# A change to a kernel

A Trainium2 kernel in raw Bass. Each change is traced through the code before it is run; then its result is given, and at the end why.

## The inputs

From the reference program:

~~~python
D_MODEL = 1024
BATCH = 1
SEQ = 128
DEPTH = 4
DEC_BATCH = 1
DEC_SEQ = 128
PAST_LEN = 128
GRID_W = 64
N_MIXERS = 4
N_LAYERS_FOURIER = (DEPTH + 3) // 4
N_LAYERS_NA = (DEPTH + 2) // 4
N_LAYERS_GMLP = (DEPTH + 1) // 4
N_LAYERS_SSD = DEPTH // 4
N_MOD = 6
EPS = 1e-6
NEG_INF = -1e30
FNET_GROUPS = 8
FNET_GROUP_DIM = D_MODEL // FNET_GROUPS
NA_HEADS = 16
NA_HEAD_DIM = D_MODEL // NA_HEADS
NA_WIN_ROWS_MAX = 8
NA_WIN_COLS = 16
NA_COL_BLOCK = 16
NA_COL_BAND = NA_COL_BLOCK + NA_WIN_COLS
CTX_Q_BLOCK = 128
GMLP_CHUNK = 128
GMLP_DFF = 2 * D_MODEL
GMLP_GROUPS = 8
GMLP_GROUP_DIM = GMLP_DFF // GMLP_GROUPS
SSD_D_INNER = 2 * D_MODEL
SSD_HEAD_DIM = 64
SSD_HEADS = SSD_D_INNER // SSD_HEAD_DIM
SSD_GROUPS = 8
SSD_STATE = 128
SSD_CONV = 4
SSD_CHUNK = 128
SSD_CONV_DIM = SSD_D_INNER + 2 * SSD_GROUPS * SSD_STATE
SSD_PROJ = SSD_D_INNER + SSD_CONV_DIM + 2 * SSD_HEADS
MOE_GROUPS = 4
MOE_EXPERTS_PER_GROUP = 4
MOE_EXPERTS = MOE_GROUPS * MOE_EXPERTS_PER_GROUP
~~~

The reference program's inputs, by name, type and shape:

~~~text
x_prompt: float32 [1, 128, 1024]
x_sample: float32 [1, 128, 1024]
cache_k: float32 [1, 1, 16, 128, 64]
cache_v: float32 [1, 1, 16, 128, 64]
state_ssm_fwd: float32 [1, 1, 32, 64, 128]
state_ssm_bwd: float32 [1, 1, 32, 64, 128]
c: float32 [1, 1024]
c_ctx: float32 [1024]
ada_w: float32 [4, 1024, 6144]
ada_b: float32 [4, 6144]
norm1_g: float32 [4, 1024]
norm2_g: float32 [4, 1024]
final_g: float32 [1024]
fnet_w_o: float32 [1, 1024, 1024]
na_w_qkv: float32 [1, 1024, 3072]
na_w_o: float32 [1, 1024, 1024]
na_rpb: float32 [1, 16, 15, 31]
gmlp_w_in: float32 [1, 1024, 4096]
gmlp_g_v: float32 [1, 2048]
gmlp_w_s: float32 [1, 8, 128, 128]
gmlp_b_s: float32 [1, 8, 128]
gmlp_w_out: float32 [1, 2048, 1024]
ssd_w_in: float32 [1, 1024, 6208]
ssd_conv_w: float32 [1, 4, 4096]
ssd_conv_b: float32 [1, 4096]
ssd_a_log: float32 [1, 2, 32]
ssd_dt_bias: float32 [1, 2, 32]
ssd_d_skip: float32 [1, 32]
ssd_g_norm: float32 [1, 2048]
ssd_w_out: float32 [1, 2048, 1024]
moe_w_gr: float32 [4, 1024, 4]
moe_b_gr: float32 [4, 4]
moe_w_er: float32 [4, 1024, 16]
moe_b_er: float32 [4, 16]
moe_w_gate: float32 [4, 16, 1024, 512]
moe_w_up: float32 [4, 16, 1024, 512]
moe_w_down: float32 [4, 16, 512, 1024]
~~~

## The kernel

This version passes the check below. Parts that the changes do not touch are left out, as marked.

~~~python
import numpy as np
import concourse.bass as bass
from concourse import mybir
from contextlib import ExitStack
FP32 = mybir.dt.float32
ALU = mybir.AluOpType
ACT = mybir.ActivationFunctionType
AX = mybir.AxisListType
P = 128
D = 1024
DC = D // P
S = 2
T = S * P
DEPTH = 4
EPS = 1e-6
RING = 4
SLOT_COLS = 512
NMOD = 6
HEADS = 16
HD = 64
E = 16
EG = 4
FF = 512
NR = EG + E
GDFF = 2048
SG = 8
HPG = 4
SH = 32
XBC = 4096
ARENA = 15616
LAYERS = (0, 1, 2, 3)
CAP = 64
SLOTS = 2 * CAP
LOGITS = 32
PAIRS = E // 2
GATHERS = 4 * (PAIRS - 1)
MERGES = 2 * (PAIRS - 1)
ROUNDS = 3
ROUND_COLS = NMOD * D // ROUNDS
QUARTERS = 4
def ada_names(l, rounds=range(ROUNDS)):
    return [f"A{l}.{r}.{q}" for r in rounds for q in range(QUARTERS)]
V_FIRST = (4, 5, 6, 7, 0, 1, 2, 3)
# ... lines 44 to 53 stand in the diff
    for j, m in enumerate(mains):
        out += [m] + after.get(j, [])
# ... lines 56 to 62 stand in the diff
MOE = []
for _x in range(PAIRS):
    MOE += [f"G{_x}.0", f"G{_x}.1", f"U{_x}.0", f"U{_x}.1"]
    if _x:
        MOE += [f"D{_x - 1}.0", f"D{_x - 1}.1"]
MOE += [f"D{PAIRS - 1}.0", f"D{PAIRS - 1}.1"]
LOADS = [(n, w) for n in range(DEPTH) for w in MIX[n] + MOE]
AT = {nw: k for k, nw in enumerate(LOADS)}
LAST = PAIRS - 1
def issued(n):
    if n == 0:
        return ada_names(0, (0,)) + ["O0", "O1"] + ada_names(0, (1, 2)) + MOE
    if n == 1:
        return MIX[1][:-4] + ["A2.0.0", "A2.0.1", "G0.0", "G0.1", "A2.0.2", "A2.0.3"] + MOE[2:]
    if n == 2:
        return MIX[2][:-4] + ["G0.0", "G0.1"] + MIX[2][-4:] + MOE[2:]
    return MIX[n] + MOE
ISSUE = [AT[_n, _w] for _n in range(DEPTH) for _w in issued(_n)]
assert sorted(ISSUE) == list(range(len(LOADS)))
def places():
    room, before, use = [None] * len(LOADS), [None] * len(LOADS), [0] * len(LOADS)
    last, uses, entered = {}, [0] * (RING + 3), set()
    for k in ISSUE:
        n, w = LOADS[k]
        expert = w[0] in "GUD" and "." in w
        start = AT[n, "G0.0"]
        if n and w in ("G0.0", "G0.1"):
            b = RING + int(w[-1])
        else:
            may = list(range(RING))
            if n == 0 or expert:
                may += [RING, RING + 1]
            if expert and not w.startswith(f"D{LAST}"):
                may += [RING + 2]
            def age(b):
                if b == RING + 2 and (n, b) not in entered:
                    return AT[n, {0: "A0.2.3", 1: "A2.0.1", 2: "O3", 3: "O3"}[n]] + 0.5
                return last.get(b, -1)
            b = min(may, key=age)
        entered.add((n, b))
        room[k], before[k], use[k] = b, last.get(b), uses[b]
        last[b] = k
        uses[b] += 1
    return room, before, use
ROOM, BEFORE, USE = places()
FIRST_IN = {(b, n): min((i for i, k in enumerate(ISSUE) if ROOM[k] == b and LOADS[k][0] == n), default=None)
            for b in range(RING, RING + 3) for n in range(DEPTH)}
VECS = [("g1", DEPTH * DC), ("g2", DEPTH * DC), ("ada_b", DEPTH * NMOD * DC), ("cond", DC * S),
        ("gv", GDFF // P), ("gn", 2 * D // P), ("conv_w", 4 * XBC // P), ("conv_b", XBC // P)]
VEC_AT, _n = {}, 0
# ... lines 113 to 118 left out
def build(nc, a, o):
    ctx = ExitStack()
    with ctx:
# ... lines 122 to 190 left out
        oT = at
# ... lines 192 to 222 left out
        psum = ctx.enter_context(nc.psum_tensor("psum", [P, 8, 512], FP32))
        ps = [psum[:, i, :] for i in range(8)]
# ... lines 225 to 252 left out
        ada_mm, ada_ev = sem("ada_mm"), sem("ada_ev")
        turn_mm, mod_ready = sem("turn_mm"), sem("mod_ready")
# ... lines 255 to 278 left out
        t_mm, pt_ready, av_mm, ot_ready = sem("probT_mm"), sem("probT_ready"), sem("av_mm"), sem("oT_ready")
# ... lines 280 to 307 left out
        def _(sp):
            def room_free(k):
# ... lines 310 to 312 left out
                if ROOM[k] >= RING and ISSUE[FIRST_IN[ROOM[k], n]] == k:
                    if ROOM[k] == RING + 2:
                        sp.wait_ge(h_ready, 8 * n + 4)
                    elif n == 1:
                        sp.wait_ge(ot_ready, S * DC)
# ... lines 318 to 322 left out
            def load(k, dst, src):
                room_free(k)
                sp.dma_start(dst, src).then_inc(full[ROOM[k]], 16)
            def dense_of(n, w):
# ... lines 327 to 334 left out
                src, j = {"Q": (a["na_w_qkv"], j), "I": (a["gmlp_w_in"], j), "X": (a["ssd_w_in"], 4 + j), "Z": (a["ssd_w_in"], j)}[kind]
                return block_of(src[0], 0, slice(j * SLOT_COLS, (j + 1) * SLOT_COLS))
            sp.dma_start(vecs[:, :], a["vecs"]).then_inc(vecs_in, 16)
            for k in ISSUE:
# ... lines 339 to 372 left out
                if w == f"D{LAST}.1":
                    sp.wait_ge(ov_known, n + 1)
                    flag = sp.value_load(ovi[0:1, 0:1], min_val=0, max_val=1)
                    with sp.If(flag > 0):
                        sp.wait_ge(v_go, 1 * n + 1)
                        with sp.Fori(0, E) as e:
                            for q, wn in enumerate(("moe_w_gate", "moe_w_up", "moe_w_down")):
# ... lines 380 to 384 left out
                                for h in range(2):
                                    c = 4 if q < 2 else 2
                                    dst = spill_w[h].rearrange("p (c n) -> p c n", c=c)
                                    src = rows[:, :, c * h:c * h + c, :].rearrange("o p c n -> p (o c) n")
                                    sp.dma_start(dst, src).then_inc(v_w, 16)
# ... lines 390 to 392 left out
        def _(pool):
            pool.memset(condp[:, :, :], 0.0).then_inc(condp_zero, 1)
            def gate_spread(n, which):
                pool.wait_ge(ada_ev, 3 * n + which + 2)
# ... lines 397 to 403 left out
            for n, l in enumerate(LAYERS):
# ... lines 405 to 428 left out
                if l == 3:
# ... lines 430 to 435 left out
                    over = lambda x: x.unsqueeze(2).to_broadcast([P, HPG, HD])
# ... lines 437 to 496 left out
        def _(pe):
            def arrive(k):
                pe.wait_ge(full[ROOM[k]], (32 if ROOM[k] == RING + 2 else 16) * (USE[k] + 1))
            def dense_chan(k, m, dst, src=at, nk=DC):
                for c in range(nk):
                    last = nc.tensor.matmul(dst, slot(k)[:, c, m * P:(m + 1) * P], src[:, c, :],
                                            start=(c == 0), stop=(c == nk - 1))
                return last
            def dense_tok(k, s, dst, src=at, c0=0, nk=DC, start=True, stop=True, cols=SLOT_COLS, wc0=0):
                for c in range(nk):
                    last = nc.tensor.matmul(dst, src[:, c0 + c, s * P:(s + 1) * P], slot(k)[:, wc0 + c, 0:cols],
# ... lines 508 to 528 left out
            def first_map():
                map_part(0, 0, 0, 0, ft, 1)
                for q in range(QUARTERS):
                    ada_slot(0, f"A0.1.{q}")
                map_part(0, 0, 1, 0, ft, 1)
                ada_turned(0, 1)
                map_part(0, 1, 0, 0, ft, 1)
                for q in range(QUARTERS):
                    ada_slot(0, f"A0.2.{q}")
                stream_turned(0, 1, 0)
                for half in range(2):
                    last = dense_tok(AT[0, "O1"], 1, ps[out_bank(0, 1, 1)][:, :], ft, half * DC // 2, DC // 2,
                                     half == 0, half == 1, wc0=half * DC // 2)
                    if half == 0:
                        ada_turned(0, 2)
# ... lines 544 to 552 left out
            def ada_slot(n, w):
                l, r, q = (int(x) for x in w[1:].split("."))
                k = AT[n, w]
                arrive(k)
                if q == 0 and 3 * l + r:
                    pe.wait_ge(ada_ev, 3 * l + r)
                for c in range(2):
                    for g in range(4):
                        last = nc.tensor.matmul(ps[7][32 * g:32 * g + 32, :], condp[:, 2 * q + c, :],
                                                slot_rows(k)[:, c, g * SLOT_COLS:(g + 1) * SLOT_COLS],
                                                start=(q == 0 and c == 0), stop=False)
                last.then_inc(slot_done, 1)
                if q == QUARTERS - 1:
                    for m in range(4):
                        for g in range(4):
                            hh, i = divmod(l * NMOD * DC + r * 16 + g * 4 + m, 96)
                            last = nc.tensor.matmul(ps[7][32 * g:32 * g + 32, m * P:(m + 1) * P],
                                                    mats[0:96, MAT_AT["ident"], i:i + 1].to_broadcast([96, 32]),
                                                    biasT[0:96, hh, :], start=False, stop=(m == 3))
                    last.then_inc(ada_mm, 1)
            def ada_turned(l, r):
                pe.wait_ge(ada_ev, 3 * l + r + 1)
                if 3 * l + r:
                    pe.wait_ge(mod_ready, 3 * l + r)
                r0, r1 = ((0, P), (64, P), (0, 64))[r]
                g0, g1 = r0 // 32, r1 // 32
                chosen = mats[r0:r1, MAT_AT["ident"], :].rearrange("p (g i) -> p g i", g=4)[:, g0:g1, 0:S]
                turned = bank(6, NMOD * DC, S)[:, r * 16:(r + 1) * 16, :].rearrange("p (g m) s -> p g m s", g=4)
                for m in range(4):
                    last = nc.tensor.matmul(turned[:, g0:g1, m, :], adarow[r0:r1, m * P:(m + 1) * P], chosen, start=True, stop=True)
                last.then_inc(turn_mm, 1)
            def ada_after(n, j):
                if j in TURNED[n]:
                    ada_turned(*TURNED[n][j])
                for w in late_ada(n)[1].get(j, []):
                    ada_slot(n, w)
# ... lines 589 to 595 left out
            def norm_transposes(n, which):
                for s in range(S):
                    stream_turned(n, which, s)
                    if n == 1:
                        if s == 0:
                            ada_slot(1, "A1.0.3")
                        else:
                            ada_turned(1, 0)
                    elif n and which == 0:
                        for w in late_ada(n)[0][s + 1:s + 2]:
                            ada_slot(n, w)
# ... lines 607 to 624 left out
            for hh in range(2):
                at0 = VEC_AT["ada_b"][0] + 96 * hh
                last = nc.tensor.transpose(bank(5, 2, P)[0:96, hh, :], vecs[:, at0:at0 + 96], mat("ident"))
# ... lines 628 to 630 left out
            for n, l in enumerate(LAYERS):
                if n == 0:
                    for q in range(QUARTERS):
                        ada_slot(0, f"A0.0.{q}")
                    ada_turned(0, 0)
                elif n == 1:
                    for q in range(3):
                        ada_slot(1, f"A1.0.{q}")
                else:
                    ada_slot(n, late_ada(n)[0][0])
                norm_transposes(n, 0)
                pe.wait_ge(at_act, S * (2 * n + 1))
                pe.wait_ge(at_dve, S * (2 * n + 1))
                if l == 0:
                    def fourier_rows(u):
                        s, gp = divmod(u, 4)
                        if u >= 2:
                            pe.wait_ge(f1_ev, u - 1)
                        for gi in range(2):
                            last = nc.tensor.matmul(bank(u % 2, 2, 256)[:, gi, :], at[:, 2 * gp + gi, s * P:(s + 1) * P],
                                                    mats[:, MAT_AT["dft_c"]:MAT_AT["dft_c"] + 2, :].rearrange("p a b -> p (a b)"),
                                                    start=True, stop=True)
                        last.then_inc(f1_mm, 1)
                    def fourier_cols(u):
                        pe.wait_ge(f1_ev, u + 1)
                        if u >= 2:
                            pe.wait_ge(ft_ready, u - 1)
                        for gi in range(2):
                            dst = bank(2 + u % 2, 2, P)[:, gi, :]
                            src = f1[:, u % 2, :].rearrange("p (g x c) -> p g x c", g=2, x=2)
                            nc.tensor.matmul(dst, src[:, gi, 0, :], mat("seq_c"), start=True, stop=False)
                            last = nc.tensor.matmul(dst, src[:, gi, 1, :], mat("seq_ns"), start=False, stop=True)
                        last.then_inc(f2_mm, 1)
                    for u in range(9):
                        if u < 8:
                            fourier_rows(u)
                        if u >= 1:
                            fourier_cols(u - 1)
                    pe.wait_ge(ft_ready, 8)
                    first_map()
                elif l == 1:
                    for j in range(6):
                        k = AT[n, f"Q{j}"]
                        arrive(k)
                        if j < 4:
                            for mh in range(2):
                                u = 2 * j + mh
                                if u >= 4:
                                    pe.wait_ge(qk_ev, u - 3)
                                for m in range(2):
                                    last = dense_chan(k, 2 * mh + m, bank(u % 4, 2, T)[:, m, :])
                                last.then_inc(slot_done if mh else qk_mm, 1)
                        else:
                            for s in range(S):
                                b = 2 * (j - 4) + s
                                pe.wait_ge(qk_ev, 5 + b)
# ... lines 687 to 697 stand in the diff
                    def scores(u):
                        s, j = divmod(u, DC)
                        if u >= 2:
                            pe.wait_ge(e_ready, u - 1)
                        dst = psum[:, 2 * (u % 2):2 * (u % 2) + 2, :]
                        for hh in range(2):
                            r = slice(HD * hh, HD * (hh + 1))
                            last = nc.tensor.matmul(dst[:, hh, 0:P], qT[r, j, s * P:(s + 1) * P], kT[r, j, s * P:(s + 1) * P],
                                                    start=True, stop=True)
                            if s:
                                last = nc.tensor.matmul(dst[:, hh, P:2 * P], qT[r, j, P:2 * P], kcT[r, j, :], start=True, stop=True)
                        last.then_inc(s_mm, 1)
                    def prob_transposes(u):
                        s, j = divmod(u, DC)
                        pe.wait_ge(p_ready, u + 1)
                        if u >= 2:
                            pe.wait_ge(pt_ready, u - 1)
                        for b in range(2 * (1 + s)):
                            last = nc.tensor.transpose(bank(4 + u % 2, 4, P)[:, b, :],
                                                       prob[:, u % 3, b * P:(b + 1) * P], mat("ident"))
                        last.then_inc(t_mm, 1)
                    def weighted_values(u):
                        s, j = divmod(u, DC)
                        pe.wait_ge(pt_ready, u + 1)
                        if u >= 2:
                            pe.wait_ge(ot_ready, u - 1)
# ... lines 724 to 730 stand in the diff
                        last.then_inc(av_mm, 1)
                    U = S * DC
                    for i in range(U + 3):
                        if i < U:
# ... lines 735 to 742 stand in the diff
                    map_part(n, 1, 0, 0, oT, 1)
                    stream_turned(n, 1, 0)
                    map_part(n, 1, 1, 0, oT, 1)
                elif l == 2:
                    for i, j in enumerate(V_FIRST):
                        k = AT[n, f"I{j}"]
                        arrive(k)
                        for x in range(2):
                            u = 2 * i + x
                            if u >= 4:
                                pe.wait_ge(m_ev, u - 3)
                            if j < 4:
                                for m in range(2):
                                    last = dense_chan(k, 2 * x + m, bank(u % 4, 2, T)[:, m, :])
                            else:
                                last = dense_tok(k, x, ps[u % 4][:, :])
                            last.then_inc(slot_done if x else m_mm, 1)
                        ada_after(n, i)
                    pe.wait_ge(small_in[2], 32)
                    pe.wait_ge(vn_ready, S)
                    for g in range(SG):
                        if g >= 4:
                            pe.wait_ge(sp_ev, g - 3)
                        else:
                            pe.wait_ge(m_ev, 13 + g)
                        for ci in range(2):
                            for s in range(S):
                                c = 2 * g + ci
                                last = nc.tensor.matmul(bank(g % 4, 2, T)[:, ci, s * P:(s + 1) * P],
                                                        vg[:, s, c * P:(c + 1) * P], wsT[:, g, :], start=True, stop=True)
                        last.then_inc(sp_mm, 1)
                    for kk in range(2):
                        for j in range(2):
                            map_part(n, 0, j, kk, uT, 2)
                    for j in range(2):
                        if j:
                            stream_turned(n, 1, 0)
                        for kk in range(2):
                            map_part(n, 1, j, kk, uT, 2)
                else:
                    k = AT[n, "DT"]
                    arrive(k)
                    for s in range(S):
                        last = dense_tok(k, s, ps[4][:, s * 64:(s + 1) * 64], cols=64)
                    last.then_inc(slot_done, 1)
                    for j in range(8):
                        k = AT[n, f"X{j}"]
                        arrive(k)
                        for x in range(2):
                            u = 2 * j + x
# ... lines 793 to 812 left out
                    def z_half(j, s, half, dst):
                        last = dense_tok(k_z + j, s, dst, c0=half * DC // 2, wc0=half * DC // 2, nk=DC // 2,
# ... lines 815 to 823 left out
                    pe.wait_ge(mod_ready, 3 * (n + 1))
# ... lines 825 to 836 left out
                    def group_outputs(u):
# ... lines 838 to 846 left out
                        for h in range(HPG):
                            last = nc.tensor.matmul(ps[3][:, h * HD:(h + 1) * HD], segs[:, u % 2, h * P:(h + 1) * P],
                                                    xtok[:, u % 4, h * HD:(h + 1) * HD], start=True, stop=True)
# ... lines 850 to 894 left out
                if n in (1, 2):
                    for q in range(2):
                        ada_slot(n, f"A{n + 1}.0.{q}")
# ... lines 898 to 903 left out
                if n in (1, 2):
                    for q in range(2, QUARTERS):
                        ada_slot(n, f"A{n + 1}.0.{q}")
# ... lines 907 to 1051 left out
                for x in range(PAIRS):
                    gate_product(x)
                    up_product(x)
                    if x:
                        if x == 1 and n in (1, 2):
                            pe.wait_ge(mod_ready, 3 * (n + 1) + 1)
# ... lines 1058 to 1061 left out
                    else:
                        if n in (1, 2):
                            ada_turned(n + 1, 0)
# ... lines 1065 to 1080 left out
        def _(act):
# ... lines 1082 to 1087 left out
            def ada_evicted(l, r):
                act.wait_ge(ada_mm, 3 * l + r + 1)
                if 3 * l + r:
                    act.wait_ge(turn_mm, 3 * l + r)
                if r == 0:
                    A(adarow[:, :], ps[7][:, :], ACT.Copy).then_inc(ada_ev, 1)
                elif r == 1:
                    if l:
                        act.wait_ge(gate_saved, 64 * (l - 1) + 32)
                    A(gaterow[0:64, :], ps[7][0:64, :], ACT.Copy)
                    A(adarow[64:P, :], ps[7][64:P, :], ACT.Copy).then_inc(ada_ev, 1)
                else:
                    if l:
                        act.wait_ge(gate_saved, 64 * l)
                    A(adarow[0:64, :], ps[7][0:64, :], ACT.Copy)
                    A(gaterow[64:P, :], ps[7][64:P, :], ACT.Copy).then_inc(ada_ev, 1)
            def late_evicted(n, j):
                if j in EVICTED[n]:
                    ada_evicted(*EVICTED[n][j])
# ... lines 1107 to 1109 left out
                if t:
                    act.wait_ge(h_ready, 8 * n + ((2, 4)[s] if which else (-2, 0)[s]))
                if s or t:
                    act.wait_ge(sq_done, S * t + s)
                A(squares[which if n else 1][:, 0, :], hid[:, s, :], ACT.Square, accum_out=stat[:, s:s + 1]).then_inc(sq_done, 1)
                act.wait_ge(var_ready, S * t + s + 1)
                A(stat[:, 4 + s:5 + s], stat[:, 2 + s:3 + s], ACT.Sqrt).then_inc(rstd_ready, 1)
            def norm_stats(n, which):
                for s in range(S):
                    stream_stats(n, which, s)
            def stream_scaled(n, which, s):
                t = 2 * n + which
                act.wait_ge(gsc_ready, 2 * n + which + 1)
                act.wait_ge(tr_mm, 4 * t + 2 * s + 1)
                for c in range(4):
                    last = A(at[:, c, s * P:(s + 1) * P], bank(2 * s, 4, P)[:, c, :], ACT.Identity,
                             scale=gscs[n % 2][:, which, c, s:s + 1], bias=modts[n % 2][:, 3 * which * DC + c, s:s + 1])
                last.then_inc(at_act, 1)
            def norm_scaled(n, which):
                for s in range(S):
                    stream_scaled(n, which, s)
            def stream_tokens(n, s):
                for h in range(2):
                    act.wait_ge(tok_mm, 4 * n + 2 * s + h + 1)
                    A(xn[:, s, :].rearrange("p (c q) -> p q c", c=DC)[:, h * 64:(h + 1) * 64, :],
                      ps[2 * s + h].rearrange("p (q c) -> p q c", c=DC), ACT.Copy).then_inc(tok_ev, 1)
            for n, l in enumerate(LAYERS):
                norm_stats(n, 0)
                if n < 2:
                    ada_evicted(n, 0)
                norm_scaled(n, 0)
                if l == 0:
                    for u in range(8):
                        act.wait_ge(f1_mm, u + 1)
                        if u >= 2:
                            act.wait_ge(f2_mm, u - 1)
                        A(f1[:, u % 2, :], ps[u % 2][:, :], ACT.Copy).then_inc(f1_ev, 1)
                    ada_evicted(0, 1)
                elif l == 1:
                    for u in range(8):
                        j, mh = divmod(u, 2)
                        if mh:
                            act.wait_ge(slot_done, AT[n, f"Q{j}"] + 1)
                        else:
                            act.wait_ge(qk_mm, j + 1)
                        if u < 4:
                            A(qT[:, 2 * u:2 * u + 2, :], bank(u % 4, 2, T), ACT.Copy, scale=HD ** -0.5).then_inc(qk_ev, 1)
                        else:
                            A(kT[:, 2 * u - 8:2 * u - 6, :], bank(u % 4, 2, T), ACT.Copy).then_inc(qk_ev, 1)
                        if mh:
# ... lines 1160 to 1165 stand in the diff
                            if i >= 3:
                                act.wait_ge(t_mm, i - 2)
                            for hh in range(2):
                                last = A(prob[:, i % 3, hh * w:(hh + 1) * w], ps[2 * (i % 2) + hh][:, 0:w], ACT.Exp,
                                         bias=nmax[:, i, hh:hh + 1], accum_out=esum[:, i, hh:hh + 1])
                            last.then_inc(e_ready, 1)
                        if i >= 2:
                            v = i - 2
                            act.wait_ge(t_mm, v + 1)
                            if v >= 2:
                                act.wait_ge(av_mm, v - 1)
                            w = 2 * P * (1 + v // DC)
                            A(probT[:, v % 2, 0:w], ps[4 + v % 2][:, 0:w], ACT.Copy).then_inc(pt_ready, 1)
                elif l == 2:
                    for u in range(16):
                        i, x = divmod(u, 2)
                        j = V_FIRST[i]
                        if x:
                            act.wait_ge(slot_done, AT[n, f"I{j}"] + 1)
                        else:
                            act.wait_ge(m_mm, i + 1)
                        if j < 4:
                            A(uT[:, 4 * j + 2 * x:4 * j + 2 * x + 2, :], bank(u % 4, 2, T), ACT.Gelu_apprx_tanh).then_inc(m_ev, 1)
                        else:
                            A(vg[:, x, (j - 4) * 512:(j - 3) * 512], ps[u % 4][:, :], ACT.Gelu_apprx_tanh).then_inc(m_ev, 1)
                        if x:
                            late_evicted(n, i)
                        if u == 7:
                            act.wait_ge(m_ev, 8)
                            for s in range(S):
                                A(acc[:, :, :].rearrange("p a b -> p (a b)"), vg[:, s, :], ACT.Square,
                                  accum_out=stat[:, 6 + s:7 + s]).then_inc(vsq, 1)
                                act.wait_ge(vsq, s + 1)
                            for s in range(S):
                                act.wait_ge(vvar, s + 1)
                                A(stat[:, 10 + s:11 + s], stat[:, 8 + s:9 + s], ACT.Sqrt).then_inc(vrstd, 1)
                else:
                    act.wait_ge(small_in[3], 48)
                    A(dtb[:, 1, :], dtb[:, 1, :], ACT.Exp).then_inc(a_exp, 1)
                    act.wait_ge(dt_abs, 1)
                    A(dtw[:, 2, :], dtw[:, 1, :], ACT.Exp).then_inc(dt_exp, 1)
                    act.wait_ge(dt_abs, 2)
                    A(dtw[:, 4, :], dtw[:, 3, :], ACT.Ln).then_inc(dt_ln, 1)
                    cw, cb = vec("conv_w"), vec("conv_b")
                    for u in range(17):
                        if u < 16:
                            j, x = divmod(u, 2)
                            if x:
                                act.wait_ge(slot_done, AT[n, f"X{j}"] + 1)
                            else:
# ... lines 1216 to 1263 left out
                    for i in range(S * SG + 1):
                        if i + 1 < S * SG:
                            operands_copied(i + 1)
                        if i < S * SG:
                            act.wait_ge(seg_ready, i + 1)
                            for h in range(HPG):
                                seg = segs[:, i % 2, h * P:(h + 1) * P]
                                hh = i % SG * HPG + h
                                last = A(seg, seg, ACT.Exp, bias=adt[:, i // SG, SH + hh:SH + hh + 1])
# ... lines 1273 to 1290 left out
                for s in range(S):
                    stream_stats(n, 1, s)
                    if n == 0 and s == 0:
                        ada_evicted(0, 2)
# ... lines 1295 to 1325 left out
                if n in (1, 2):
                    ada_evicted(n + 1, 0)
# ... lines 1328 to 1352 left out
        def _(dve):
# ... lines 1354 to 1389 left out
            def modulation(l, r):
                modt = modts[l % 2]
                dve.wait_ge(turn_mm, 3 * l + r + 1)
                if r == 0 and l >= 2:
                    dve.wait_ge(at_act, S * 2 * (l - 1))
                cols = (slice(0, 16), slice(24, 32), slice(32, 40))[r]
                V.tensor_copy(modt[:, cols, :], bank(6, NMOD * DC, S)[:, cols, :]).then_inc(mod_ready, 1)
                if r != 1:
                    w = r // 2
                    dve.wait_ge(mod_ready, 3 * l + r + 1)
                    g = vec("g1" if w == 0 else "g2")[:, l * DC:(l + 1) * DC]
                    V.scalar_tensor_tensor(gscs[l % 2][:, w, :, :], modt[:, (3 * w + 1) * DC:(3 * w + 2) * DC, :], 1.0,
                                           g.unsqueeze(2).to_broadcast([P, DC, S]), ALU.add, ALU.mult).then_inc(gsc_ready, 1)
            def add_mixer(n, k_last):
                t = 2 * n + 1
                for i in range(2 * S):
# ... lines 1406 to 1420 left out
                    if i == 2:
                        if n == 0:
                            modulation(0, 2)
# ... lines 1424 to 1517 left out
                link(V.tensor_tensor(u, u, chosen, ALU.subtract))
                link(V.tensor_tensor(slot_of, u, at_a, ALU.add))
                link(V.tensor_tensor(kept, kept, w16[:, :, :], ALU.mult))
                link(V.tensor_tensor(slot_w, of_half(kept, 0), of_half(kept, 1), ALU.add))
            def build_onehot(n, x):
                dve.wait_ge(xg_mm, (GATHERS + 2) * n + 2 + 4 * (x - 1))
                dve.wait_ge(gt_mm, PAIRS * n + x)
                shape = [P, S, SLOTS]
                of_pair = lambda v: v[:, :, x:x + 1].to_broadcast(shape)
                slots = mat("iota").unsqueeze(1).to_broadcast(shape)
                link(V.tensor_tensor(onehot[:, :, :], slots, of_pair(slot_of), ALU.is_equal))
                V.tensor_tensor(onehot_w[:, :, :], onehot[:, :, :], of_pair(slot_w), ALU.mult).then_inc(onehot_ready, 1)
            def merged(n, x, t):
                if t == 0:
                    starts = taken[:, 1, :].rearrange("p (e x) -> p e x", e=2)[:, :, x:x + 1].to_broadcast([P, 2, CAP])
                    link(V.tensor_tensor(of_late[:, :, :], mats[:, MAT_AT["iota"], 0:CAP].unsqueeze(1).to_broadcast([P, 2, CAP]), starts, ALU.is_ge))
                dve.wait_ge(xg_mm, (GATHERS + 2) * n + 2 + 4 * (x - 1) + 2 * t + 2)
                dve.wait_ge(xg_ev, 2 * (PAIRS * n + x) + t + 1)
                V.copy_predicated(xg[:, x % 2, 4 * t:4 * t + 4, :],
                                  of_late[:, :, :].rearrange("p e j -> p (e j)").unsqueeze(1).to_broadcast([P, 4, P]),
                                  bank(5, 4, P)).then_inc(xg_merged, 1)
            for n, l in enumerate(LAYERS):
                if n == 0:
                    for s in range(S):
                        norm_root(0, s)
                        norm_scale(0, s)
                    V.memset(wr[:, :, :, NR:LOGITS], 0.0)
                    link(V.memset(taken[:, 0:1, :], 0.0))
                    link(V.tensor_tensor(parts[:, 0, :], mat("iota"), mat("ident"), ALU.mult))
                    link(V.tensor_reduce(tidx[:, 0:1], parts[:, 0, :], AX.X, ALU.add))
                    V.tensor_reduce(fold[:, :], mat("ident").rearrange("p (g i) -> p i g", g=P // LOGITS), AX.X, ALU.add).then_inc(fold_ready, 1)
                    modulation(0, 0)
                if n == 1:
                    modulation(1, 0)
                for s in range(S):
                    stream_modulated(n, 0, s)
                if l == 0:
                    for u in range(8):
                        s, gp = divmod(u, 4)
                        dve.wait_ge(f2_mm, u + 1)
                        V.tensor_copy(ft[:, 2 * gp:2 * gp + 2, s * P:(s + 1) * P], bank(2 + u % 2, 2, P)).then_inc(ft_ready, 1)
                    dve.wait_ge(consts_in, 16 * 4)
                    V.tensor_copy(wr[:, :, :, 0:EG], routers[:, 0, 0:128].rearrange("p (l c e) -> p l c e", l=DEPTH, c=DC))
                    V.tensor_copy(wr[:, :, :, EG:NR], routers[:, 0, 128:640].rearrange("p (l c e) -> p l c e", l=DEPTH, c=DC))
                    V.tensor_copy(rbias[:, :, 0:EG], routers[:, 0, 640:656].rearrange("p (l e) -> p l e", l=DEPTH))
                    V.tensor_copy(rbias[:, :, EG:NR], routers[:, 0, 656:720].rearrange("p (l e) -> p l e", l=DEPTH)).then_inc(routers_ready, 1)
                    dve.wait_ge(routers_ready, 1)
                    modulation(0, 1)
                    add_mixer(n, [AT[n, "O0"], AT[n, "O1"]])
                elif l == 1:
# ... lines 1568 to 1574 stand in the diff
                                dve.wait_ge(slot_done, AT[n, f"Q{4 + j}"] + 1)
                            else:
                                dve.wait_ge(v_mm, j + 1)
                            V.tensor_copy(vtok[:, s, j * 512:(j + 1) * 512], ps[2 * j + s][:, :]).then_inc(v_ev, 1)
                    for h in range(2):
                        dve.wait_ge(kt_mm, h + 1)
                        V.tensor_copy(xn[:, 0, h * 512:(h + 1) * 512], ps[4 + h][:, :]).then_inc(kt_ev, 1)
                    U = S * DC
                    for i in range(U + 4):
                        if i < U:
                            s, j = divmod(i, DC)
                            dve.wait_ge(s_mm, i + 1)
                            sc = psum[:, 2 * (i % 2):2 * (i % 2) + 2, 0:P * (1 + s)]
                            if s:
                                link(V.tensor_tensor(sc[:, :, 0:P], sc[:, :, 0:P], rpb[:, 2 * j:2 * j + 2, :], ALU.add))
                            V.tensor_reduce(nmax[:, i, :], sc, AX.X, ALU.max, negate=True).then_inc(nm_ready, 1)
                        if 1 <= i <= U:
                            v = i - 1
                            w = P * (1 + v // DC)
                            dve.wait_ge(e_ready, v + 1)
                            link(V.reciprocal(rsum[:, v, :], esum[:, v, :]))
                            pr = prob[:, v % 3, 0:2 * w].rearrange("p (h k) -> p h k", h=2)
                            V.tensor_tensor(pr, pr, rsum[:, v, :].unsqueeze(2).to_broadcast([P, 2, w]), ALU.mult).then_inc(p_ready, 1)
                        if i >= 4:
# ... lines 1599 to 1605 stand in the diff
                    modulation(n, 1)
                    modulation(n, 2)
                    for s in range(S):
                        dve.wait_ge(vsq, s + 1)
                        root_input(6 + s, 8 + s, GDFF, vvar)
                    for s in range(S):
                        dve.wait_ge(vrstd, s + 1)
                        V.tensor_scalar(vg[:, s, :], vg[:, s, :], stat[:, 10 + s:11 + s], None, ALU.mult).then_inc(vn_ready, 1)
                    dve.wait_ge(small_in[2], 32)
                    gv = vec("gv")
                    for g in range(SG):
                        dve.wait_ge(sp_mm, g + 1)
                        for ci in range(2):
                            c = 2 * g + ci
                            link(V.scalar_tensor_tensor(
                                gt[:, ci, :].rearrange("p (s t) -> p s t", s=S),
                                bank(g % 4, 2, T)[:, ci, :].rearrange("p (s t) -> p s t", s=S), gv[:, c:c + 1],
                                bs[:, g, :].unsqueeze(1).to_broadcast([P, S, P]), ALU.mult, ALU.add))
                            last = V.tensor_tensor(uT[:, c, :], uT[:, c, :], gt[:, ci, :], ALU.mult)
                        last.then_inc(sp_ev, 1)
                    add_mixer(n, [AT[n, "O1"], AT[n, "O3"]])
                else:
                    dve.wait_ge(slot_done, AT[n, "DT"] + 1)
                    dve.wait_ge(small_in[3], 48)
                    W = lambda q: dtw[:, q, :]
                    W2 = lambda q: dtw[:, q, :].rearrange("p (s h) -> p s h", s=S)
                    both = lambda r: dtb[:, r, :].unsqueeze(1).to_broadcast([P, S, 64])
                    link(V.tensor_tensor(W2(0), bank(4, S, 64), both(0), ALU.add))
                    V.scalar_tensor_tensor(W(1), W(0), -1.0, W(0), ALU.mult, ALU.min).then_inc(dt_abs, 1)
                    dve.wait_ge(dt_exp, 1)
                    V.tensor_scalar(W(3), W(2), 1.0, None, ALU.add).then_inc(dt_abs, 1)
                    dve.wait_ge(dt_abs, 2)
                    link(V.tensor_scalar(W(5), W(3), -1.0, None, ALU.add))
                    link(V.tensor_scalar(W(6), W(5), 0.0, None, ALU.is_equal))
                    link(V.tensor_tensor(W(5), W(5), W(6), ALU.add))
                    link(V.reciprocal(W(5), W(5)))
                    dve.wait_ge(dt_ln, 1)
                    link(V.tensor_tensor(W(4), W(4), W(6), ALU.add))
                    link(V.tensor_tensor(W(4), W(4), W(5), ALU.mult))
                    link(V.tensor_tensor(W(4), W(4), W(2), ALU.mult))
                    link(V.scalar_tensor_tensor(W(7), W(0), 0.0, W(4), ALU.max, ALU.add))
                    dve.wait_ge(a_exp, 1)
                    V.scalar_tensor_tensor(adt[:, :, :], W2(7), -1.0, both(1), ALU.mult, ALU.mult).then_inc(adt_ready, 1)
                    cw = vec("conv_w")
                    for u in range(16):
                        if u in (2, 6):
                            modulation(n, u // 4 + 1)
                        dve.wait_ge(x_b, u + 1)
                        for tap, (o0, i0, w) in ((0, (2, 0, P - 2)), (1, (1, 0, P - 1)), (3, (0, 1, P - 1))):
                            for m in range(2):
# ... lines 1656 to 1669 left out
                    over = lambda x: x.unsqueeze(2).to_broadcast([P, HPG, HD])
# ... lines 1671 to 1673 left out
                    def group_operands(u):
# ... lines 1675 to 1679 left out
                        for h in range(HPG):
                            hh = g * HPG + h
                            last = V.scalar_tensor_tensor(segs[:, u % 2, h * P:(h + 1) * P], rows[:, 0, h, :], adt[:, s, hh:hh + 1], rows[:, 1, h, :],
# ... lines 1683 to 1685 left out
                        for h in range(HPG):
                            hh = g * HPG + h
                            mw = mixw[:, u % 2, h * P:(h + 1) * P]
                            last = V.scalar_tensor_tensor(mw, cbm[:, t, :], W2(7)[:, s, hh:hh + 1], mw, ALU.mult, ALU.add)
# ... lines 1690 to 1722 left out
                    add_mixer(n, [AT[n, "O1"], AT[n, "O3"]])
# ... lines 1724 to 1771 left out
                for x in range(PAIRS):
                    activated(x)
                    if x == 0 and n in (1, 2):
                        modulation(n + 1, 0)
# ... lines 1776 to 1810 left out
_OUTS = [("y_prompt", (1, P, D)), ("y_sample", (1, P, D)),
         ("new_cache_k", (1, 1, HEADS, P, HD)), ("new_cache_v", (1, 1, HEADS, P, HD)),
         ("new_state_ssm_fwd", (1, 1, SH, HD, P)), ("new_state_ssm_bwd", (1, 1, SH, HD, P))]
# ... lines 1814 to 1826 left out
def lay_out(x):
# ... lines 1828 to 1841 left out
    arrays["cache_kT"] = np.ascontiguousarray(x["cache_k"][0, 0].reshape(DC, 2, P, HD).transpose(1, 3, 0, 2).reshape(P, DC, P))
# ... lines 1843 to 1857 left out
~~~

## The check

Each version is built for the chip and then run in the instruction-level simulator with its race detector on. The run must end, and the outputs must be finite and agree with the reference within bounds. A version can fail by a data race, a semaphore race, a deadlock, NaN or inf, wrong values, a read of memory that it has not written, or a refusal by the build. The simulator fills memory that was never written with NaN and refuses most reads of bytes that still belong to an earlier tile.

## Change 1, to the kernel above

~~~diff
--- before.py
+++ after.py
@@ -44,10 +44,10 @@
 def late_ada(n):
     rest = ada_names(n, (1, 2))
     if n == 1:
-        return [], {0: rest[0:2], 1: rest[2:4], 2: rest[4:6], 3: rest[6:8]}
+        return [], {0: rest[0:2], 1: rest[2:4]}
     return rest[:3], {0: rest[3:4], 1: rest[4:6], 2: rest[6:8]}
-EVICTED = {1: {1: (1, 1), 3: (1, 2)}, 2: {0: (2, 1), 2: (2, 2)}, 3: {0: (3, 1), 2: (3, 2)}}
-TURNED = {1: {2: (1, 1), 4: (1, 2)}, 2: {1: (2, 1), 3: (2, 2)}, 3: {1: (3, 1), 3: (3, 2)}}
+EVICTED = {1: {1: (1, 1)}, 2: {0: (2, 1), 2: (2, 2)}, 3: {0: (3, 1), 2: (3, 2)}}
+TURNED = {1: {2: (1, 1)}, 2: {1: (2, 1), 3: (2, 2)}, 3: {1: (3, 1), 3: (3, 2)}}
 def mixed(n, mains, lead=()):
     head, after = late_ada(n)
     out = list(head) + list(lead)
@@ -56,7 +56,7 @@
     return out
 MIX = [
     ada_names(0, (0, 1)) + ["O0"] + ada_names(0, (2,)) + ["O1"],
-    ada_names(1, (0,)) + mixed(1, [f"Q{j}" for j in range(6)]) + ["O0", "O1"] + ada_names(2, (0,)),
+    ada_names(1, (0,)) + mixed(1, [f"Q{j}" for j in range(6)]) + ada_names(1, (2,)) + ["O0", "O1"] + ada_names(2, (0,)),
     mixed(2, [f"I{j}" for j in V_FIRST]) + [f"O{j}" for j in range(4)] + ada_names(3, (0,)),
     mixed(3, [f"X{j}" for j in range(8)], ["DT"]) + [f"Z{j}" for j in range(4)] + [f"O{j}" for j in range(4)],
 ]
@@ -687,11 +687,11 @@
                                 last = dense_tok(k, s, ps[b][:, :])
                                 last.then_inc(slot_done if s else v_mm, 1)
                         ada_after(n, j)
-                    pe.wait_ge(mod_ready, 3 * (n + 1))
                     for h in range(2):
                         for c in range(4):
                             last = nc.tensor.transpose(bank(4 + h, 4, P)[:, c, :], kT[:, 4 * h + c, 0:P], mat("ident"))
                         last.then_inc(kt_mm, 1)
+                    ada_slot(1, "A1.2.0")
                     pe.wait_ge(small_in[1], 48)
                     pe.wait_ge(kt_ev, 2)
                     pe.wait_ge(v_ev, 4)
@@ -724,7 +724,7 @@
                         pT = probT[:, u % 2, :].rearrange("p (b q) -> p b q", b=4)
                         for hh in range(2):
                             cols = slice((2 * j + hh) * HD, (2 * j + hh + 1) * HD)
-                            dst = ps[6 + u % 2][HD * hh:HD * (hh + 1), 0:P]
+                            dst = ps[6 + u % 2][HD * hh:HD * (hh + 1), P:2 * P]
                             last = nc.tensor.matmul(dst, vtok[:, s, cols], pT[:, hh * (1 + s), :], start=True, stop=(s == 0))
                             if s:
                                 last = nc.tensor.matmul(dst, vctx[:, 0, cols], pT[:, 2 * hh + 1, :], start=False, stop=True)
@@ -735,8 +735,14 @@
                             scores(i)
                         if 2 <= i <= U + 1:
                             prob_transposes(i - 2)
+                        if i < 3:
+                            ada_slot(1, f"A1.2.{i + 1}")
+                        if i == 4:
+                            pe.wait_ge(ada_ev, 6)
                         if i >= 3:
                             weighted_values(i - 3)
+                        if i == 5:
+                            ada_turned(1, 2)
                     pe.wait_ge(ot_ready, U)
                     map_part(n, 0, 0, 0, oT, 1)
                     map_part(n, 0, 1, 0, oT, 1)
@@ -1160,6 +1166,8 @@
                             late_evicted(n, j)
                     U = S * DC
                     for i in range(U + 2):
+                        if i == 3:
+                            ada_evicted(1, 2)
                         if i < U:
                             w = P * (1 + i // DC)
                             act.wait_ge(nm_ready, i + 1)
@@ -1568,7 +1576,6 @@
                     dve.wait_ge(small_in[1], 48)
                     link(V.tensor_tensor(rpb, rpb, mat("na_mask").unsqueeze(1).to_broadcast([P, HEADS, P]), ALU.add))
                     modulation(n, 1)
-                    modulation(n, 2)
                     for j in range(2):
                         for s in range(S):
                             if s:
@@ -1599,7 +1606,9 @@
                             v = i - 4
                             s, j = divmod(v, DC)
                             dve.wait_ge(av_mm, v + 1)
-                            V.tensor_copy(oT[:, j, s * P:(s + 1) * P], ps[6 + v % 2][:, 0:P]).then_inc(ot_ready, 1)
+                            V.tensor_copy(oT[:, j, s * P:(s + 1) * P], ps[6 + v % 2][:, P:2 * P]).then_inc(ot_ready, 1)
+                        if i == 6:
+                            modulation(1, 2)
                     dve.wait_ge(kv_out, 32)
                     add_mixer(n, [AT[n, "O0"], AT[n, "O1"]])
                 elif l == 2:
~~~

### Trace

**Step 1. The hunks in order.**
- `late_ada(1)` drops `rest[4:8]`, so A1.2.0 to A1.2.3 leave the Q loop. `EVICTED[1]` and `TURNED[1]` lose (1, 2).
- `MIX[1]` puts `ada_names(1, (2,))` after Q5 and before O0. This touches `LOADS`, `AT`, `ISSUE` and the slots.
- PE drops `pe.wait_ge(mod_ready, 3 * (n + 1))` (value 6) and adds `ada_slot(1, "A1.2.0")` after the kT transposes (bank 7).
- `weighted_values` writes columns `P:2 * P` of banks 6/7 in place of `0:P`.
- The PE attention loop gains three ada slots at i = 0..2, a wait `ada_ev` 6 at i = 4 and `ada_turned(1, 2)` at i = 5 (bank 6).
- ACT gains `ada_evicted(1, 2)` at i = 3 (bank 7, adarow, gaterow).
- DVE loses the early `modulation(n, 2)`, reads `P:2 * P` and gains `modulation(1, 2)` at i = 6 (bank 6).

**Step 2. Does the load order still match the PE order?** New `MIX[1]`: A1.0.0-3, Q0, A1.1.0-1, Q1, A1.1.2-3, Q2..Q5, A1.2.0-3, O0, O1, A2.0.0-3. PE takes Q5, then A1.2.0 before the loop, then `f"A1.2.{i + 1}"` for i = 0, 1, 2, which are .1, .2, .3, then the map slots. `slot_done` therefore rises in `AT` order, and waits such as `AT[n, f"Q{j}"] + 1` keep their meaning. `issued(1)` slices off only the last four names, still A2.0.x, so the permutation assert holds. The wait `ot_ready, S * DC` on SP falls at the first entry into rooms 4 and 5, at G0.0, issued after A1.2.3, O0 and O1. No A1.2 load sits behind it.

**Step 3. Do the ada counters line up?** A1.2.0 waits `ada_ev` 5, given by `ada_evicted(1, 1)` after Q1. A1.2.3 ends with `ada_mm` reaching 6. `ada_evicted(1, 2)` waits `ada_mm` 6, `turn_mm` 5 (`ada_turned(1, 1)` at j = 2) and `gate_saved` 64, as it did formerly. `ada_turned(1, 2)` waits `ada_ev` 6 and `mod_ready` 5. `modulation(1, 2)` waits `turn_mm` 6. The values agree. Pool's position for the gate spread of round 2 stands in left-out lines; nothing is concluded from it.

**Step 4. Can the loop deadlock?** ACT at i = 3 needs PE's i = 2 to finish: scores(2) waits `e_ready` 1, prob_transposes(0) waits `p_ready` 1. ACT gives `e_ready` 1 at i = 0 and DVE gives `p_ready` 1 at i = 1. PE at i = 3: scores(3) waits `e_ready` 2, wv(0) waits `pt_ready` 1, given by ACT at i = 2. PE at i = 4 waits `ada_ev` 6, which ACT gives before its exp(3). DVE at i = 6 waits `turn_mm` 6, from PE i = 5, while PE i = 5 needs `e_ready` 4, `p_ready` 4 and `ot_ready` 1, the last from DVE i = 4. No cycle shows.

**Step 5. Bank 7.** The ada sums occupy all 512 columns from A1.2.0 to the eviction. The first value write to bank 7 is wv(1) at i = 4, behind `pe.wait_ge(ada_ev, 6)`. wv(0) at i = 3 goes to bank 6. The sums' `start` clear is in bank 7 only. This closes on the i = 4 wait.

**Step 6. The removed wait.** `mod_ready` 6 stood before bank 6 columns 0:128 were overwritten by wv. Turned data lies within 48 * 2 = 96 fp32 columns, 0..95, and values now occupy 128..255. wv(0) does not destroy data already turned. `modulation(1, 1)` is ahead of the DVE attention loop, hence before `nm_ready` 1, `e_ready` 1, and so before wv(0). Kept data survives the `start=True` matmuls, since, as the Trainium skill states under PSUM, only the bits of the bank are cleared, never the bytes.

**Step 7. Does `ada_turned(1, 2)` meet a DVE read of bank 6?** PE at i = 5 issues wv(2) (bank 6, after `ot_ready` 1), then the turn matmuls. DVE's copy of v = 0 is done by `ot_ready` 1. The copy of v = 1 is in bank 7. The copy of v = 2 is in DVE i = 6, after `dve.wait_ge(s_mm, 7)`; scores(6) follows the turn on PE, and matmuls complete in program order by the tensor engine page. That closes it: the copy comes after the turn.

**Step 8. Does `modulation(1, 2)` meet a PE write of bank 6?** DVE i = 6 runs nmax(6), the product for v = 5, the copy of v = 2 (`ot_ready` 3), then `V.tensor_copy(modt[:, cols, :], bank(6, ...)[:, cols, :])` with cols 32:40, fp32 columns 64..79, all 128 partitions. The next PE write to bank 6 is wv(4) at i = 7. Its waits:
- scores(7): `e_ready` 6, from ACT i = 5.
- prob_transposes(5): `p_ready` 6, given in DVE i = 6 before the copy, and `pt_ready` 4.
- wv(4): `pt_ready` 5 (ACT i = 6, needing `nm_ready` 7 and `t_mm` 5) and `ot_ready` 3, from the copy directly ahead of the modulation.

None of these is raised by the modulation or after it. The first that would be is `nm_ready` 8, in DVE i = 7, which leads to `e_ready` 8, needed only by scores(9). So wv(4) may write bank 6, columns 128..255, partitions 0..127, while DVE reads columns 64..79 of that bank. The bytes are disjoint but the bank and quadrants are the same. The Trainium skill on PSUM says two engines in one bank and quadrant collide even at disjoint columns, and that guarding goes by bank, not address.

**Step 9. How close in time?** `pt_ready` 5 needs two exps and one 256-column copy after `nm_ready` 7; DVE needs a reciprocal, a product and the copy before the modulation starts. The two chains are of like length, so overlap is plausible and no wait excludes it. For later trips DVE only copies, and `ot_ready` orders each pair.

**Step 10. Remaining places.** `adarow[0:64]` is rewritten after `turn_mm` 5. `modts[1]` columns 32:40 and `gscs` get written before DVE reaches `add_mixer`; `stream_scaled` waits `gsc_ready`. The kT transposes use banks 4 and 5, and their kT inputs are covered by the `qk_ev` 8 wait of the last V unit. Operands keep legal sizes: 128 columns inside one bank.

**Step 11. Weighing.** Counters, values and deadlock checks close. What stays open is the bank 6 pair of step 8: the DVE modulation read against wv(4), with the former guard `mod_ready` 6 removed and nothing in its place. Finite values would stay right, since the columns are disjoint; the expected first failure is a reported PSUM bank conflict. The doubt is whether the detector counts disjoint columns of one bank without an observed overlap.

Verdict before the run: it fails with a data race (chance of passing: 40 in 100).

### Result

The version failed with a data race.

~~~text
PsumBankConflict: PSUM bank conflict (core 0): PE WRITE(psum) and the earlier DVE READ(psum) both use PSUM bank 6, partitions 0-31, and nothing orders them: the earlier instruction is DVE instruction #275 and engine PE is only synchronized with DVE instructions through #274.
Prior Instruction I-9661 : DVE TensorCopy wait:S[turn_mm]>=6 out=[dt.float32@modt1_set+64:[[96, 128], [1, 16]]] in=[dt.float32@psum_set+3136:[[4096, 128], [1, 16]]]  update:S[mod_ready]++1
Current Instruction I-2875 :  PE Matmult wait:S[oT_ready]>=3 out=[dt.float32@psum_set+3200:[[4096, 64], [1, 128]]] in=[dt.float32@arena_set+13824:[[15616, 128], [1, 128]], dt.float32@arena_set+4608:[[15616, 128], [1, 64]]] start_tensor_calc=True stop_tensor_calc=True tile_size=(128, 64) tile_position=(0, 0) 
Prior Instruction Traceback:
  File
~~~

## Trying a fix

Step 8 found this fault: DVE #275 is `modulation(1, 2)`, reading offset 3136, bank 6 column 64. The PE matmul waiting `oT_ready` 3 is wv(4), writing offset 3200, column 128. A repair must put that read before wv(4); `mod_ready` 6, awaited at i = 7, does so.

~~~diff
--- before.py
+++ after.py
@@ -740,4 +740,6 @@
                         if i == 4:
                             pe.wait_ge(ada_ev, 6)
+                        if i == 7:
+                            pe.wait_ge(mod_ready, 6)
                         if i >= 3:
                             weighted_values(i - 3)
~~~

`mod_ready` reaches 6 when the copy out of bank 6 completes, and every later value write there follows the wait. DVE reaches that copy with `s_mm` 7, `e_ready` 6, `av_mm` 3 and `turn_mm` 6, all obtainable before PE stops at i = 7, so no cycle arises. Bank 7 already has its wait at i = 4. The remaining risk is a hidden fault in the moved loads or in Pool's left-out gate code. Chance of passing: 88 in 100.

The patched version passed the check.

The run confirms that waiting for `mod_ready` 6 at i = 7 orders the modulation read before wv(4), and that no deadlock or hidden fault follows in the check; the patched version was not run on a chip. The patch cures the fault and keeps every line of the change. It gives up only the overlap of PE's work from wv(4) on with that modulation copy. No printed line shows another place to mend. The word "must" in the try is too strong: the read placed after wv(4) and before wv(6), with a wait on each side, would also meet the rule.

## Why change 1 failed

The rule is that two engines using one PSUM bank and quadrant need an order between them, whatever columns they touch. It comes from the Trainium skill's PSUM page, and the check applies it too. Moving the values to `P:2 * P` separated bytes and left the bank shared.

In the passing kernel `pe.wait_ge(mod_ready, 3 * (n + 1))`, placed ahead of the attention loop, held PE until the early `modulation(n, 2)` had read the bank.

A result on the chip can be harmed: the same page reports collisions at disjoint columns of one bank and quadrant, with colliding reads mostly wrong. Whether the two overlap in time there was not run.

The trace in hindsight. The forecast of the trace was right. Step 8 decided it: it named the two accesses, columns 64..79, and `ot_ready` 3 as raised just ahead of the modulation.

One false aside in step 8: `e_ready` 8 is "needed only by scores(9)". DVE also waits for it, through `dve.wait_ge(e_ready, v + 1)` at v = 7. On PE the finding stands. Step 11 also says that the values would stay right because the columns are disjoint; that is false for a chip, where a colliding read can return wrong data even then.

Step 9's timing was a guess, and the check did not depend on it: the message objects because "nothing orders them". That settles the doubt of step 11 about disjoint columns without an observed overlap. Step 3 left Pool's gate spread to unseen lines. The failing run stopped in the attention loop, so it did not settle that; the patched version passed the whole check with it.

To carry over. When a PSUM read is moved into a loop that writes the same bank from another engine, look for a wait on that read's own increment, or on one ordered after it, before the next write to the bank. An increment from the instruction just ahead of it does not cover it, and disjoint columns do not help.
